# A change to a kernel

A Trainium2 kernel in raw Bass. Each change is traced through the code before it is run; then its result is given, and at the end why.

## The inputs

From the reference program:

~~~python
D_MODEL = 1024
BATCH = 1
SEQ = 512
DEPTH = 1
D_FF = 2816
RMS_EPS = 1e-6
N_DIR = 2
D_HYENA = 512
HYENA_ORDER = 2
HYENA_BANDS = 16
HYENA_EMB = 2 * HYENA_BANDS + 1
HYENA_FFN = 64
HYENA_MIN_DECAY = abs(math.log(1e-2)) / 1.5
HYENA_MAX_DECAY = abs(math.log(1e-2)) / 0.3
FILTER_EPS = 1e-6
D_RWKV = 512
RWKV_HEAD = 64
RWKV_HEADS = D_RWKV // RWKV_HEAD
DECAY_LORA = 64
AAA_LORA = 64
GATE_LORA = 160
GN_EPS = 64e-5
N_HY_IN = 3 * D_HYENA
N_RW_IN = 3 * D_RWKV + N_DIR * (DECAY_LORA + AAA_LORA) + GATE_LORA
N_GATE = 2 * D_MODEL
N_IN = N_HY_IN + N_RW_IN + N_GATE
DEPTH_2 = 2
N_A = DEPTH_2 // 2
N_B = DEPTH_2 - N_A
A_HEADS = 8
A_QK_DIM = D_MODEL // 2 // A_HEADS
A_V_DIM = D_MODEL // A_HEADS
A_QK_W = A_HEADS * A_QK_DIM
A_V_W = A_HEADS * A_V_DIM
A_IN_WIDTH = 2 * A_QK_W + A_V_W + 2 * A_HEADS + A_V_W
A_CHUNK = 128
B_HEADS = 8
B_Q_LORA = 384
B_KV_LORA = 256
B_NOPE = 128
B_ROPE = 64
B_V = 128
B_QBLOCK = 128
ROPE_THETA = 10000.0
D_FF_2 = 4 * D_MODEL
EPS = 1e-6
def setup_inputs(seed=0):
    out = dict(first_inputs(seed))
    for name, value in second_inputs(seed + 1).items():
        if name != "x":
            out[name + "_2"] = value
    return out
def setup_inputs(seed=0):
    import zlib
    import numpy as np
    out = dict(_drawn_inputs(seed))
    spreads = {}
    factors = {'rw_w2': 3.657,
     'rw_k_k': 5.124,
     'rw_k_a': 3.487,
     'rw_ln_w': 4.85,
     'rw_ln_b': 8.0,
     'ffn2_norm': 3.066,
     'norm_g_2': 3.071,
     'a_head_g_2': 8.0,
     'kv_ada_b_2': 3.66,
     'kv_norm_g_2': 8.0,
     'kv_latent_g_2': 8.0,
     'b_q_latent_g_2': 8.0}
    for name, (base, spread) in spreads.items():
        noise = np.random.default_rng([zlib.crc32(name.encode()), seed]).standard_normal(out[name].shape)
        drawn = base * np.exp(spread * noise) if base else spread * noise
        out[name] = __import__('jax').numpy.asarray(drawn.astype(out[name].dtype))
    for name, factor in factors.items():
        out[name] = (out[name] * factor).astype(out[name].dtype)
    return out
~~~

## The kernel

This version passes the check below. Parts that the changes do not touch are left out, as marked.

~~~python
import math
from contextlib import ExitStack
import numpy as np
import concourse.bass as bass
from concourse import mybir
F32 = mybir.dt.float32
F32R = mybir.dt.float32r
ACT = mybir.ActivationFunctionType
ALU = mybir.AluOpType
AX = mybir.AxisListType
P = 128
D = 1024
L = 512
DT = D // P
TT = L // P
D_FF = 2816
# ... lines 17 to 26 left out
CH = 64
# ... lines 28 to 32 left out
A_HEADS = 8
A_QK = 64
A_IN = 3088
B_HEADS = 8
Q_LORA = 384
KV_LORA = 256
NOPE = 128
# ... lines 40 to 59 left out
for _name, _rows, _ in VECTORS:
# ... lines 61 to 64 left out
ROW_TILES = -(-_at // P)
# ... lines 66 to 68 left out
    def __init__(self, sem):
        self.sem, self.n = sem, 0
# ... lines 71 to 74 left out
MOST_SEMAPHORES = 30
# ... lines 76 to 84 left out
                def _(pool):
                    pool.sem_clear(range(first, last + 1))
# ... lines 87 to 92 left out
        sem = stack.enter_context(nc.semaphore(name))
# ... lines 94 to 96 left out
def opened(nc, stack, tag, n=MOST_SEMAPHORES):
    Semaphores.room(nc, n)
    sb = lambda name, shape: stack.enter_context(nc.sbuf_tensor(f"{tag}_{name}", shape, F32))
    pb = lambda name, shape: stack.enter_context(nc.psum_tensor(f"{tag}_{name}", shape, F32))
    sem = lambda name: Semaphores.take(nc, stack, f"{tag}_{name}")
    return sb, pb, sem
def col_at(t, c):
    return t[:, bass.ds(c, 1)]
def col(e, name, i=0, parts=P, base=0):
    c = COL[name] + i
    return e.cols[base:base + parts, c:c + 1]
def load_constants(nc, e, I):
    with ExitStack() as s:
        sb, pb, sem = opened(nc, s, "init")
        rows = sb("rows", [P, ROW_TILES, P])
# ... lines 112 to 115 left out
        block = s.enter_context(nc.Block())
        pieces = []
# ... lines 118 to 133 left out
        for row, k, width, src in pieces:
# ... lines 135 to 139 left out
        def _(sp):
            xv = I["x"][0].rearrange("(t p) d -> p t d", p=P)
            sp.dma_start(e.ident[:, :], I["c_ident"]).then_inc(tables_in, 16)
            sp.dma_start(e.heads[:, :], I["c_heads"]).then_inc(tables_in, 16)
            for t in range(TT):
                sp.dma_start(xin[:, t, :], xv[:, t, :]).then_inc(x_in, 16)
            sp.wait_ge(rows_zero, 1)
            for row, k, width, src in split:
                sp.dma_start(rows[row % P:row % P + k, row // P, 0:width], src).then_inc(rows_in, 16)
        @block.vector
        def _(dve):
            nc.vector.memset(rows[:, :, :], 0.0).then_inc(rows_zero, 1)
            nc.vector.memset(e.ones[:, :], 1.0)
            nc.vector.memset(e.eps[:, :], EPS)
            for k in range(DT):
                dve.wait_ge(x_t, k + 1)
                nc.vector.tensor_copy(e.x[:, k, :], ps[:, k % 4, :]).then_inc(x_c, 1)
            dve.wait_ge(vec_t, 1)
            nc.vector.tensor_copy(e.cols[:, :], ps[:, 4, 0:ROW_TILES * P]).then_inc(vec_c, 1)
# ... lines 159 to 173 left out
def norm_programs(nc, e, sb, pb, sem, src, n, hi, lo, gain, shift=None, scale=None, root=None,
# ... lines 175 to 184 left out
    inv_ready, rs_ready, steps = sem("n_inv"), sem("n_rs"), sem("n_steps")
# ... lines 186 to 217 left out
    st = Steps(steps)
    def dve_sums(eng):
# ... lines 220 to 224 left out
        for k in range(n // 2 + n % 2):
# ... lines 226 to 228 left out
            if 2 * k + 1 < n:
                ins = nc.vector.tensor_tensor(pair[:, k % 2, :], sq[:, 2 * (k % 2), :], sq[:, 2 * (k % 2) + 1, :], ALU.add)
            else:
                ins = nc.vector.tensor_copy(pair[:, k % 2, :], sq[:, 2 * (k % 2), :])
            ins.then_inc(pair_ready, 1)
    def dve_parts(eng):
        if not known:
# ... lines 236 to 238 left out
            nc.vector.reciprocal(rs, rs).then_inc(inv_ready, 1)
            eng.wait_ge(rs_ready, 1)
# ... lines 241 to 263 left out
def cut_programs(nc, e, sb, pb, sem, src, n, hi, lo, scratch=None):
# ... lines 265 to 273 left out
    def act(eng):
        for k in range(n):
            nc.scalar.activation(hi[:, k, :], src[:, k, :], ACT.Copy).then_inc(hi_ready, 1)
# ... lines 277 to 287 left out
class Gemm:
    def __init__(self, w, kt, x, tiles, kind, dst=None, func=ACT.Copy, factor=1.0, gate=None, taps=None,
                 parts=None, side=None):
        self.w, self.kt, self.x, self.tiles, self.kind, self.dst = w, kt, x, tiles, kind, dst
        self.func, self.factor, self.gate, self.taps, self.parts, self.side = func, factor, gate, taps, parts, side
        self.feeds, self.of_tile = None, {}
class Norm:
    def __init__(self, src, n, gain, dst=None, work=None, kind="parts", shift=None, scale=None, gate=None,
                 onto=None, root=None, known=False, fed=None, grown=None):
        self.src, self.n, self.gain, self.dst, self.work, self.kind = src, n, gain, dst, work, kind
        self.shift, self.scale, self.gate, self.onto = shift, scale, gate, onto
        self.root, self.known, self.fed, self.grown = root, known, fed, grown
        if fed is not None:
            fed.feeds = self
class Cut:
    def __init__(self, src, n, dst, fed=None):
# ... lines 304 to 309 stand in the diff
    def __init__(self):
        self.n = 0
    def up(self, by=1):
        self.n += by
        return self.n
def lay_out(steps, ahead=0):
    done, over, act_out, dve_out, uses, merged = (Count() for _ in range(6))
    squares, norms, pieces, grown_even, grown_odd, his, los_dve, los_pool = (Count() for _ in range(8))
# ... lines 318 to 320 left out
    for place, st in enumerate(steps):
# ... lines 322 to 369 left out
        ends = place + 1 == len(steps) or isinstance(steps[place + 1], Gemm)
        st.at_boundary = leads[-1].items[-1] if after_norm and ends else None
        if isinstance(st, Norm):
            if not st.known:
                st.square = [squares.up() for _ in range(st.n)]
                st.order, st.saves = norms.up(), saves.n
                if st.root is not None:
                    saves.up()
            st.g_at = factors
            factors += st.scale is not None or st.gate is not None
# ... lines 380 to 385 stand in the diff
            st.lo_n = [(los_pool if st.on_pool[k] else los_dve).up() for k in range(st.n)]
    return items
def ring_memory(nc, stack, tag):
    return stack.enter_context(nc.sbuf_tensor(f"{tag}_raw", [P, 2, 2 * DT * P], F32))
# ... lines 390 to 392 left out
    st, ks = it.gemm, slice(it.k0, it.k1)
    at = it.gi * L if st.kind == "tokens" else it.js[0] * P
    return st.w.rearrange("(k p) n -> p k n", p=P)[:, ks, at:at + it.wide]
class Ahead:
    def __init__(self, steps, raw, n=2):
        self.steps, self.items, self.raw, self.n = steps, lay_out(steps, n), raw, n
# ... lines 399 to 403 left out
def dense_buffers(nc, stack, tag, raw=None):
    b = Kept()
    b.raw = ring_memory(nc, stack, tag) if raw is None else raw
    b.wh, b.wl = (stack.enter_context(nc.sbuf_tensor(f"{tag}_{n}", [P, 2, 2 * DT * P], F32R)) for n in ("wh", "wl"))
    b.f = stack.enter_context(nc.sbuf_tensor(f"{tag}_f", [P, 4, L], F32))
    b.sq = b.f[:, 0:3, :]
    b.root = stack.enter_context(nc.sbuf_tensor(f"{tag}_sd", [P, 2, P], F32))
    b.g = stack.enter_context(nc.sbuf_tensor(f"{tag}_g", [P, 4, DT], F32))
    return b
def dense(nc, e, tag, steps, buf, guest=None, ahead=None):
# ... lines 414 to 416 left out
    with ExitStack() as s:
        sb, pb, sem = opened(nc, s, tag, 40)
# ... lines 419 to 424 left out
        squared, summed, rooted, inverted, spread = (sem("squared"), sem("summed"), sem("rooted"), sem("inverted"),
                                                     sem("spread"))
# ... lines 427 to 432 stand in the diff
        if with_side:
            widest = max(g.side[1] for g in with_side)
# ... lines 435 to 438 left out
        block = s.enter_context(nc.Block())
# ... lines 440 to 447 left out
        def wait_hi(eng, x, k):
# ... lines 449 to 451 left out
            else:
                eng.wait_ge(hi_out, x.hi_n[k])
# ... lines 454 to 459 left out
        def wait_source(eng, st, k):
# ... lines 461 to 468 left out
            elif isinstance(st, Norm) and st.grown is not None:
                if st.grown.kind == "replace":
                    eng.wait_ge(pieces, st.grown.piece[k])
# ... lines 472 to 492 left out
        def _(pe):
# ... lines 494 to 587 left out
            for st in steps:
                if isinstance(st, Gemm):
                    fed = st.feeds if isinstance(st.feeds, Norm) else None
# ... lines 591 to 615 left out
        def _(act):
            def upper(it):
# ... lines 618 to 625 left out
                nc.scalar.activation(slot(wh, it), slot(raw, it), ACT.Copy).then_inc(hi_ready, 1)
            def square(st, k):
# ... lines 628 to 630 left out
                nc.scalar.activation(sq[:, st.square[k] % 3, :], st.src[:, k, :], ACT.Square).then_inc(squared, 1)
            def take_out(it):
# ... lines 633 to 655 left out
                elif st.kind == "tokens":
                    for t in range(TT):
                        act.wait_ge(tile_done, it.done[t])
                        nc.scalar.activation(st.dst[:, t, it.gi * L:(it.gi + 1) * L], ps[:, t, :], ACT.Copy)\
                            .then_inc(act_out, 1)
                if isinstance(st.feeds, Norm):
                    for j in it.js:
                        square(st.feeds, j)
# ... lines 664 to 671 stand in the diff
                    else:
                        nc.scalar.activation(st.dst[0][:, k, :], st.work[:, k, :], ACT.Identity,
                                             bias=st.shift[:, k:k + 1]).then_inc(hi_out, 1)
                else:
                    wait_source(act, st, k)
                    nc.scalar.activation(st.dst[0][:, k, :], st.src[:, k, :], ACT.Copy).then_inc(hi_out, 1)
            def root(st):
                act.wait_ge(summed, st.square[-1])
                nc.scalar.activation(sd[:, 0, :], sums[:, 0:P], ACT.Sqrt, bias=e.eps[:, 0:1], scale=1.0 / (st.n * P))\
# ... lines 681 to 686 left out
            for st in steps:
# ... lines 688 to 696 left out
                if isinstance(st, Norm) and not st.known:
                    if st.fed is None:
                        for k in range(st.n):
                            square(st, k)
                    if started == 0:
                        upper(items[0])
# ... lines 703 to 709 stand in the diff
                            upper(items[0])
                if isinstance(st, Norm) and st.root is not None and not st.known:
                    act.wait_ge(pieces, st.piece[-1])
                    nc.scalar.activation(st.root, rs[:, :], ACT.Copy).then_inc(saved, 1)
# ... lines 714 to 716 left out
                elif st.at_boundary and following(st.at_boundary):
                    upper(following(st.at_boundary))
        @block.vector
        def _(dve):
            st_ = Steps(steps_done)
            def then(ins):
                dve.wait_ge(steps_done, st_.mark(ins))
# ... lines 724 to 772 left out
            def side_half(st, i):
# ... lines 774 to 776 left out
                for kk in range(DT // 2):
                    k = i % 2 * (DT // 2) + kk
                    if k == 0:
                        if st.side_at + i // 2 > 0:
                            dve.wait_ge(side_sum, st.side_at + i // 2)
                        ins = nc.vector.tensor_scalar(acc[:, 0:cols], sraw[:, kk, 0:cols], cond[:, k:k + 1], None, ALU.mult)
                    else:
                        dve.wait_ge(side_step, DT // 2 * half + kk)
                        ins = nc.vector.scalar_tensor_tensor(acc[:, 0:cols], sraw[:, kk, 0:cols], cond[:, k:k + 1],
                                                             acc[:, 0:cols], ALU.mult, ALU.add)
                    ins.then_inc(side_step, 1)
# ... lines 788 to 795 left out
            def second_part(st, k):
                dve.wait_ge(hi_out, st.hi_n[k])
                hi, lo = (d[:, k, :] for d in st.dst)
                src = st.work[:, k, :] if isinstance(st, Norm) else st.src[:, k, :]
                if st.shift is None:
                    nc.vector.tensor_tensor(lo, src, hi.bitcast(F32), ALU.subtract).then_inc(lo_dve, 1)
# ... lines 802 to 804 left out
            def factors(st):
                g = buf.g[:, st.g_at, 0:st.n]
                if st.scale is not None:
                    then(nc.vector.scalar_tensor_tensor(g, st.scale, 1.0, st.gain, ALU.add, ALU.mult))
                elif st.gate is not None:
                    then(nc.vector.tensor_tensor(g, st.gate, st.gain, ALU.mult))
                else:
                    g = st.gain
                return g
# ... lines 814 to 819 stand in the diff
                    by = st.root
                else:
# ... lines 822 to 824 left out
                for k in range(st.n):
                    gk = g[:, k:k + 1]
                    if st.kind == "onto":
                        nc.vector.scalar_tensor_tensor(st.src[:, k, :], st.src[:, k, :], gk, by, ALU.mult, ALU.mult)\
                            .then_inc(pieces, 1)
                        if k % 2 == 1:
                            dve.wait_ge(pieces, st.piece[k - 1])
                            nc.vector.tensor_tensor(st.onto[:, k - 1, :], st.onto[:, k - 1, :], st.src[:, k - 1, :],
                                                    ALU.add).then_inc(grown_even, 1)
                    else:
                        out = st.work if st.kind == "parts" else st.dst
                        nc.vector.scalar_tensor_tensor(out[:, k, :], st.src[:, k, :], gk, by, ALU.mult, ALU.mult)\
                            .then_inc(pieces, 1)
# ... lines 838 to 842 left out
            for st in steps:
# ... lines 844 to 857 left out
                        owed = st
                    continue
# ... lines 860 to 866 stand in the diff
                if st.kind == "parts":
                    for k in range(st.n):
# ... lines 869 to 873 left out
                elif st.at_boundary and following(st.at_boundary):
# ... lines 875 to 878 left out
        def _(pool):
# ... lines 880 to 887 left out
            def second_part(st, k):
                pool.wait_ge(hi_out, st.hi_n[k])
                hi, lo = (d[:, k, :] for d in st.dst)
                src = st.work[:, k, :] if isinstance(st, Norm) else st.src[:, k, :]
                nc.gpsimd.tensor_tensor(lo, src, hi.bitcast(F32), ALU.subtract).then_inc(lo_pool, 1)
            for st in steps:
# ... lines 894 to 903 left out
                elif st.kind == "onto":
                    for k in range(1, st.n, 2):
                        pool.wait_ge(pieces, st.piece[k])
# ... lines 907 to 912 left out
def two_parts(nc, stack, name, n):
    return [stack.enter_context(nc.sbuf_tensor(f"{name}_{p}", [P, n, L], F32R)) for p in ("hi", "lo")]
# ... lines 915 to 924 left out
def normed(nc, e, src, n, x, gain, shift=None, scale=None, root=None, known=False):
# ... lines 926 to 928 left out
def load_tables(nc, tag, pairs):
    with ExitStack() as s:
        sb, pb, sem = opened(nc, s, tag)
        loaded = sem("loaded")
        block = s.enter_context(nc.Block())
        @block.sync
        def _(sp):
            for dst, src in pairs:
                sp.dma_start(dst, src).then_inc(loaded, 16)
            sp.wait_ge(loaded, 16 * len(pairs))
def position_order():
    return np.concatenate([np.arange(0, L, 2), np.arange(1, L, 2)])
def shape_tables():
# ... lines 942 to 984 left out
    inv = (10000.0 ** (-np.arange(32, dtype=f32).astype(np.float64) / 32)).astype(f32)
# ... lines 986 to 994 left out
        z_ready, y_ready, sin_ready, steps = sem("f_z"), sem("f_y"), sem("f_sin"), sem("f_steps")
        st = Steps(steps)
# ... lines 997 to 1026 left out
        def then(dve, ins):
            dve.wait_ge(steps, st.mark(ins))
# ... lines 1029 to 1056 left out
def hyena_spectra(nc, e, h2, filt, cos, sin, spec):
    with ExitStack() as s:
        sb, pb, sem = opened(nc, s, "hys")
# ... lines 1060 to 1071 left out
        inv_ready, rs_ready, k_done, k_out = sem("inv_ready"), sem("rs_ready"), sem("k_done"), sem("k_out")
        even_out, scaled = sem("even_out"), sem("scaled")
        steps = sem("steps")
        block = s.enter_context(nc.Block())
        N = 2 * TT
        @block.tensor
        def _(pe):
            for o in range(2):
# ... lines 1080 to 1091 left out
                for j in range(4):
                    m = o * 4 + j
                    part, f = j // 2, j % 2
# ... lines 1095 to 1163 left out
        def _(pool):
            for o in range(2):
                pool.wait_ge(rs_ready, o + 1)
                for j in range(4):
                    for i in range(2):
                        pool.wait_ge(k_out, 2 * (o * 4 + j) + i + 1)
                        d = spec[:, o, j // 2, 2 * i + j % 2, :]
                        nc.gpsimd.tensor_tensor(d, d, rs[:, 1, :], ALU.mult).then_inc(scaled, 1)
# ... lines 1172 to 1178 left out
    source, gate, result = (v, x1), (x1, x2), (x1, z2)
    with ExitStack() as s:
        sb, pb, sem = opened(nc, s, "hyl")
# ... lines 1182 to 1193 left out
        back_ready, o_done, o_out, gated = sem("back"), sem("o_done"), sem("o_out"), sem("gated")
        arrived = sem("arrived")
        block = s.enter_context(nc.Block())
        @block.sync
        def _(sp):
            ahead.load(sp, arrived)
            ahead.arrive(sp, arrived)
# ... lines 1201 to 1343 left out
    norm = Norm(e.x[:, :, :], DT, columns(e, "mix_norm", DT), dst=h, work=floats(e, 0, DT), root=e.root[:, :], known=True)
    steps = [norm, Gemm(I["w_in"][:, 0:N_HY], DT, h, n, "copy", dst=u, parts=norm,
                        taps=(lambda j: uc[:, j, :], at("hy_conv_w", n), at("hy_conv_w", 0), at("hy_conv_w", 2 * n),
                              at("hy_conv_b", 0)))]
# ... lines 1348 to 1360 left out
def rwkv_features(nc, e, I, rkv, lora, lw, a, g, kk, bonus):
    r, k, v = rkv[:, 0:RT, :], rkv[:, RT:2 * RT, :], rkv[:, 2 * RT:3 * RT, :]
    us = lora
    WD, AD, GD = 0, 1, 2
    rest = N_RW - MU_ROWS * P
    with ExitStack() as s:
        sb, pb, sem = opened(nc, s, "rwf")
# ... lines 1368 to 1377 left out
        kks_ready, sq_ready, n_done, n_root, steps = sem("kks"), sem("sq"), sem("n_done"), sem("n_root"), sem("steps")
        rk_ready, b_done, b_out = sem("rk"), sem("b_done"), sem("b_out")
        block = s.enter_context(nc.Block())
        @block.sync
        def _(sp):
            sp.dma_start(w2[:, :], I["rw_w2"].rearrange("d r c -> (d r) c")).then_inc(loaded, 16)
            sp.dma_start(a2[:, :], I["rw_a2"].rearrange("d r c -> (d r) c")).then_inc(loaded, 16)
            sp.dma_start(g2[:, :], I["rw_g2"][0:P, :]).then_inc(loaded, 16)
            sp.dma_start(g2b[:, :], I["rw_g2"][P:P + rest, :]).then_inc(loaded, 16)
# ... lines 1387 to 1436 left out
        def _(pool):
            for c in range(RT):
                nc.gpsimd.tensor_scalar(kks[:, c, :], k[:, c, :], col(e, "rw_k_k", c), None, ALU.mult)\
                    .then_inc(kks_ready, 1)
# ... lines 1441 to 1443 left out
            def then(ins):
                dve.wait_ge(steps, st.mark(ins))
# ... lines 1446 to 1466 left out
QL = 128
# ... lines 1468 to 1479 left out
        sb, pb, sem = opened(nc, s, "rws", 45)
# ... lines 1481 to 1495 left out
        logs_done, exps_done, kd_done, scaled, steps = (sem("logs_done"), sem("exps_done"), sem("kd_done"),
                                                        sem("scaled"), sem("steps"))
# ... lines 1498 to 1505 left out
        block = s.enter_context(nc.Block())
# ... lines 1507 to 1519 left out
        def _(sp):
            sp.dma_start(reset[:, :], I["c_reset"]).then_inc(loaded, 16)
            sp.dma_start(scan_mask[:, :, :], I["c_scan"].rearrange("p (d t) -> p d t", d=2)).then_inc(loaded, 16)
            sp.dma_start(levels[:, :, :], I["c_levels"].rearrange("p (k t) -> p k t", t=CH)).then_inc(loaded, 16)
# ... lines 1524 to 1746 left out
            def then(ins):
                dve.wait_ge(steps, st.mark(ins))
# ... lines 1749 to 1904 left out
def rwkv_group_norm(nc, e, y, bonus, g, ahead):
    with ExitStack() as s:
        sb, pb, sem = opened(nc, s, "rwn")
# ... lines 1908 to 1910 left out
        inv_ready, rs_ready, steps, arrived = sem("inv"), sem("rs_ready"), sem("steps"), sem("arrived")
        block = s.enter_context(nc.Block())
        @block.sync
        def _(sp):
            ahead.load(sp, arrived)
            ahead.arrive(sp, arrived)
        @block.tensor
        def _(pe):
            for c in range(RT):
                if c >= 2:
                    pe.wait_ge(cen_ready, c - 1)
                nc.tensor.matmul(ps[:, c % 2, :], e.heads[:, :], y[:, c, :], start=True, stop=True).then_inc(m_done, 1)
            for c in range(RT):
                pe.wait_ge(sq_ready, c + 1)
                if c >= 2:
                    pe.wait_ge(inv_ready, c - 1)
                nc.tensor.matmul(pv[:, c % 2, :], e.heads[:, :], sq[:, c, :], start=True, stop=True).then_inc(v_done, 1)
        @block.scalar
        def _(act):
            for c in range(RT):
                act.wait_ge(cen_ready, c + 1)
                nc.scalar.activation(sq[:, c, :], cen[:, c, :], ACT.Square).then_inc(sq_ready, 1)
            for c in range(RT):
                act.wait_ge(inv_ready, c + 1)
                nc.scalar.activation(rs[:, c, :], rs[:, c, :], ACT.Sqrt).then_inc(rs_ready, 1)
# ... lines 1936 to 1938 left out
            def then(ins):
                dve.wait_ge(steps, st.mark(ins))
# ... lines 1941 to 1966 left out
        sb, pb, sem = opened(nc, s, "columns")
        summed = sem("summed")
        block = s.enter_context(nc.Block())
        n, mu = MU_ROWS + 1, COL["rw_mu"]
        @block.scalar
        def _(act):
            nc.scalar.activation(e.cond[:, :], e.cols[:, COL["c_2"]:COL["c_2"] + DT], ACT.Silu)
        @block.vector
        def _(dve):
            nc.vector.tensor_tensor(e.shift_keep[:, :], e.cols[:, mu:mu + n], e.cols[:, mu + n:mu + 2 * n],
                                    ALU.add).then_inc(summed, 1)
            dve.wait_ge(summed, 1)
            nc.vector.tensor_scalar(e.shift_keep[:, :], e.shift_keep[:, :], -1.0, 1.0, ALU.mult, ALU.add)
def mlstm_gates(nc, e, I, h, rows, ccol, cosr, sinr, beside, behind):
    H = A_HEADS
    def programs(sb, pb, sem, links):
# ... lines 1983 to 1987 left out
        inv = sb("inv", [P, 1])
# ... lines 1989 to 1991 left out
        r_ready, abs_ready, c_ready, steps = sem("g_r"), sem("g_abs"), sem("g_c"), sem("g_steps")
        st = Steps(steps)
# ... lines 1994 to 1996 left out
        def sync(sp, at):
# ... lines 1998 to 2005 left out
            sp.dma_start(inv[:, :], I["c_invfreq"]).then_inc(angles_in, 16)
# ... lines 2007 to 2019 left out
        def act(eng, at):
            if at == first:
                eng.wait_ge(loaded, 32)
                nc.scalar.activation(wh[:, :, :], raw[:, :, :], ACT.Copy).then_inc(hi_ready, 1)
# ... lines 2024 to 2029 left out
            if at == first + 2:
# ... lines 2031 to 2033 left out
                nc.scalar.activation(f[:, :], pg[32:32 + H, :], ACT.Copy).then_inc(act_done, 1)
# ... lines 2035 to 2047 left out
        def then(dve, ins):
            dve.wait_ge(steps, st.mark(ins))
        def dve(eng, at):
# ... lines 2051 to 2067 left out
            if at == first + 3:
# ... lines 2069 to 2072 left out
                then(eng, nc.vector.tensor_tensor_scan(M[:, :], zeros[:, :], ig[:, :], 0.0, ALU.add, ALU.max))
                nc.vector.tensor_tensor(m[:, :], F[:, :], M[:, :], ALU.add).then_inc(dve_done, 1)
                nc.vector.tensor_scalar(rows[:, 0, :], M[:, :], -1.0, None, ALU.mult).then_inc(dve_done, 1)
# ... lines 2076 to 2082 stand in the diff
        sel, causal = sb("sel", [H, H, P]), sb("causal", [P, P])
        dT, pT = sb("dT", [P, 3, L]), sb("pT", [P, 3, L])
        negM, floor, den = sb("negM", [P, 3, L]), sb("floor", [P, 3, L]), sb("den", [P, 2, L])
        sq = sb("sq", [P, 2, L])
        pm, pe_, pS, pn, pd = (pb("pm", [P, L]), pb("pe", [P, L]), pb("pS", [P, 2, L]),
                               pb("pn", [P, 2, L]), pb("pd", [P, 2, L]))
        loaded, rows_done, rows_out, s_done = sem("loaded"), sem("rows_done"), sem("rows_out"), sem("s_done")
        arg_ready, d_ready, p_ready, p_masked = sem("arg"), sem("d_ready"), sem("p_ready"), sem("p_masked")
# ... lines 2091 to 2096 stand in the diff
        def _(sp):
            sp.dma_start(sel[:, :, :], I["c_sel"].rearrange("k (h p) -> k h p", h=H)).then_inc(loaded, 16)
            sp.dma_start(causal[:, :], I["c_causal"]).then_inc(loaded, 16)
            ahead.load(sp, arrived)
            ahead.arrive(sp, arrived)
        @block.tensor
        def _(pe):
# ... lines 2104 to 2109 left out
            def mean(h):
                pe.wait_ge(squared, 2 * h + 1)
# ... lines 2112 to 2114 left out
            def scores(n):
# ... lines 2116 to 2119 left out
                nc.tensor.matmul(pS[:, n % 2, j * P:L], qk[hs, H // 2 + h // 2, j * P:(j + 1) * P],
                                 qk[hs, h // 2, j * P:L], start=True, stop=True).then_inc(s_done, 1)
# ... lines 2122 to 2125 left out
            for n, (h, j) in enumerate(units):
# ... lines 2127 to 2133 left out
                if j == 0 and h >= 2:
                    pe.wait_ge(out_done, h - 1)
                    pe.wait_ge(squared, 2 * (h - 1))
# ... lines 2137 to 2144 left out
        def _(act):
            def take_rows(h):
# ... lines 2147 to 2149 left out
                nc.scalar.activation(negM[:, h % 3, :], pm[:, :], ACT.Copy).then_inc(rows_out, 1)
                nc.scalar.activation(floor[:, h % 3, :], pe_[:, :], ACT.Copy).then_inc(rows_out, 1)
            def take_sum(h):
# ... lines 2153 to 2156 left out
                nc.scalar.activation(sq[:, h % 2, :], pn[:, h % 2, :], ACT.Square).then_inc(squared, 1)
                nc.scalar.activation(out[:, h, :], pn[:, h % 2, :], ACT.Copy).then_inc(squared, 1)
            take_rows(0)
            for n, (h, j) in enumerate(units):
                act.wait_ge(arg_ready, n + 1)
                nc.scalar.activation(dT[:, n % 3, j * P:L], dT[:, n % 3, j * P:L], ACT.Exp).then_inc(d_ready, 1)
                if j == 0 and h > 0:
# ... lines 2164 to 2169 stand in the diff
            st = Steps(steps)
            def then(ins):
                dve.wait_ge(steps, st.mark(ins))
# ... lines 2173 to 2177 left out
            def finish(h):
                dve.wait_ge(steps, st.n)
                dve.wait_ge(mean_done, h + 1)
                nc.vector.scalar_tensor_tensor(inv[:, h, :], pd[:, h % 2, :], 1.0 / P, den[:, h % 2, :],
                                               ALU.mult, ALU.add).then_inc(out_done, 1)
# ... lines 2183 to 2189 stand in the diff
                    dve.wait_ge(rows_out, 2 * h + 2)
                if n >= 3:
                    dve.wait_ge(p_ready, n - 2)
                nc.vector.tensor_scalar(dT[:, n % 3, j * P:L], negM[:, h % 3, j * P:L], ccol[:, j, h:h + 1], 0.0,
# ... lines 2194 to 2196 left out
            for n, (h, j) in enumerate(units):
# ... lines 2198 to 2206 left out
                    floored(h - 1)
                if j == 3 and h > 0:
# ... lines 2209 to 2219 stand in the diff
            for n, (h, j) in enumerate(units):
# ... lines 2221 to 2250 stand in the diff
    st.mark(nc.vector.tensor_tensor(t2, p2, sn, ALU.mult))
    st.mark(nc.vector.tensor_tensor(t3, p2, cs, ALU.mult))
# ... lines 2253 to 2259 left out
def mla_keys_a(nc, e, I, h, before, ckv, cosr, sinr, kr, early):
    with ExitStack() as s:
        sb, pb, sem = opened(nc, s, "ka")
        raw = sb("raw", [P, 2, DT, P])
        wh, wl = (s.enter_context(nc.sbuf_tensor(f"ka_{n}", [P, 4, DT, P], F32R)) for n in ("wh", "wl"))
# ... lines 2265 to 2268 left out
        done, steps = sem("done"), sem("steps")
        first = before(sb, pb, sem)
        block = s.enter_context(nc.Block())
        block.gpsimd(first.pool)
        @block.sync
        def _(sp):
# ... lines 2275 to 2283 left out
            for dst, src in early:
                sp.dma_start(dst, src).then_inc(early_in, 16)
            sp.wait_ge(early_in, 16 * len(early))
        @block.tensor
        def _(pe):
            for k in range(first.count):
                first.wait_part(pe, k)
            for j in range(4):
                pe.wait_ge(lo_ready, j + 1)
                three_passes(nc, ps[:, j, :], lambda k: wh[:, j, k, :], lambda k: wl[:, j, k, :],
                             lambda k: h[0][:, k, :], lambda k: h[1][:, k, :], DT).then_inc(done, 1)
        def upper(act, j):
            act.wait_ge(loaded[j % 2], 32 if j < 2 else 48)
            nc.scalar.activation(wh[:, j, :, :], raw[:, j % 2, :, :], ACT.Copy).then_inc(hi_ready, 1)
# ... lines 2298 to 2302 left out
        def _(act):
            first.act[0](act)
            first.act[1](act)
            for j in range(4):
                upper(act, j)
            for j in range(2):
                act.wait_ge(done, j + 3)
                nc.scalar.activation(ckv[:, j, :], ps[:, 2 + j, :], ACT.Copy)
        @block.vector
        def _(dve):
            first.dve[0](dve)
            first.dve[1](dve)
            for j in range(4):
                lower(dve, j)
            st = Steps(steps)
            dve.wait_ge(done, 2)
            rotate(nc, dve, steps, st, ps[0:32, 0, :], ps[0:32, 1, :], cosr, sinr, 32,
                   t1[:, :], t2[:, :], t3[:, :], t4[:, :])
            nc.vector.tensor_tensor(kr[0:32, :], t1[:, :], t2[:, :], ALU.subtract)
            nc.vector.tensor_tensor(kr[32:64, :], t3[:, :], t4[:, :], ALU.add)
def mla_queries(nc, e, I, cq, before, cosr, sinr, qn, qr):
    H, KT = B_HEADS, Q_LORA // P
    with ExitStack() as s:
        sb, pb, sem = opened(nc, s, "qb")
        raw = sb("raw", [P, KT, H, NOPE + ROPE])
        rope = sb("rope", [P, KT, 2, H, 32])
        wh, wl = (s.enter_context(nc.sbuf_tensor(f"qb_{n}", [P, KT, H, NOPE], F32R)) for n in ("wh", "wl"))
# ... lines 2330 to 2333 left out
        hi_ready, lo_ready, r_done, steps = sem("hi_ready"), sem("lo_ready"), sem("r_done"), sem("steps")
        first = before(sb, pb, sem)
        block = s.enter_context(nc.Block())
        @block.sync
        def _(sp):
            sp.dma_start(raw[:, :, :, :], I["b_w_q_b_2"][0].rearrange("(k p) (h n) -> p k h n", p=P, h=H))\
                .then_inc(loaded, 16)
        @block.gpsimd
        def _(pool):
            pool.wait_ge(loaded, 16)
            for k in range(KT):
                for half in range(2):
                    at = NOPE + 32 * half
                    nc.gpsimd.tensor_copy(rope[:, k, half, :, :], raw[:, k, :, at:at + 32]).then_inc(sorted_, 1)
            first.pool(pool)
# ... lines 2349 to 2366 left out
        def _(act):
            first.act[0](act)
            act.wait_ge(loaded, 16)
            for k in range(KT):
                ins = nc.scalar.activation(wh[:, k, :, :], raw[:, k, :, 0:NOPE], ACT.Copy)
            ins.then_inc(hi_ready, 1)
            act.wait_ge(sorted_, 2 * KT)
            nc.scalar.activation(rh[:, :, :, :, :], rope[:, :, :, :, :], ACT.Copy).then_inc(hi_ready, 1)
            first.act[1](act)
            for h in range(H):
                act.wait_ge(n_done, h + 1)
                nc.scalar.activation(qn[:, h, :], pn[:, h % 2, :], ACT.Copy).then_inc(n_out, 1)
        @block.vector
        def _(dve):
            first.dve[0](dve)
            dve.wait_ge(hi_ready, 1)
            for k in range(KT):
                ins = nc.vector.tensor_tensor(wl[:, k, :, :], raw[:, k, :, 0:NOPE], wh[:, k, :, :].bitcast(F32),
# ... lines 2385 to 2400 left out
def mla_attention(nc, e, I, qn, qr, kn, kr, v, out, ahead):
    H = B_HEADS
    scale = (NOPE + ROPE) ** -0.5
    with ExitStack() as s:
        sb, pb, sem = opened(nc, s, "at")
        mask = sb("mask", [P, P])
        mx, nm, total, inv = (sb(n, [P, 3]) for n in ("mx", "nm", "total", "inv"))
# ... lines 2408 to 2411 left out
        out_done, steps, arrived = sem("out_done"), sem("steps"), sem("arrived")
        block = s.enter_context(nc.Block())
# ... lines 2414 to 2416 left out
        def _(sp):
            sp.dma_start(mask[:, :], I["c_causal_row"]).then_inc(loaded, 16)
            ahead.load(sp, arrived)
            ahead.arrive(sp, arrived)
# ... lines 2421 to 2459 left out
            def then(ins):
                dve.wait_ge(steps, st.mark(ins))
# ... lines 2462 to 2515 left out
def mla_keys_values_b(nc, e, raw_k, raw_v, c, before, kn, v):
    H = B_HEADS
    with ExitStack() as s:
        sb, pb, sem = opened(nc, s, "kvb")
# ... lines 2520 to 2524 left out
        block = s.enter_context(nc.Block())
# ... lines 2526 to 2549 left out
        def _(act):
            first.act[0](act)
            nc.scalar.activation(kh[:, :, :, :], raw_k[:, :, :, :], ACT.Copy).then_inc(hi_ready, 1)
            first.act[1](act)
            nc.scalar.activation(vh[:, :, :, :], raw_v[:, :, :, :], ACT.Copy).then_inc(hi_ready, 1)
            for n in range(N):
                act.wait_ge(done, n + 1)
                t, half = (n - H) % TT, (n - H) // TT
                dst = kn[:, n, :] if n < H else v[:, t, half * 512:(half + 1) * 512]
                nc.scalar.activation(dst, ps[:, n % 4, :], ACT.Copy).then_inc(taken, 1)
        @block.vector
        def _(dve):
            first.dve[0](dve)
            for i, (raw, wh, wl) in enumerate(((raw_k, kh, kl), (raw_v, vh, vl))):
                dve.wait_ge(hi_ready, i + 1)
                nc.vector.tensor_tensor(wl[:, :, :, :], raw[:, :, :, :], wh[:, :, :, :].bitcast(F32), ALU.subtract)\
                    .then_inc(lo_ready, 1)
                if i == 0:
                    first.dve[1](dve)
def mla_mixer(nc, e, I, cosr, sinr, cq, y):
    H = B_HEADS
# ... lines 2571 to 2573 left out
    with ExitStack() as s2:
        part = lambda name, shape: s2.enter_context(nc.sbuf_tensor(f"mla_{name}", shape, F32))
# ... lines 2576 to 2580 left out
        mla_keys_a(nc, e, I, hk, normed(nc, e, e.x, DT, hk, lambda k: col(e, "kv_norm_g_2", k),
                                        shift=lambda k: e.kvada[:, k:k + 1],
# ... lines 2583 to 2593 left out
def mlp_steps(e, I, l, y, h, fed, sides=(None, None)):
    part = lambda i: e.ada[:, l, i * DT:(i + 1) * DT]
    gain = lambda i: columns(e, "norm_g_2", DT, (4 * l + i) * DT)
# ... lines 2597 to 2601 left out
    norm = Norm(e.x[:, :, :], DT, gain(2), dst=h, work=t, shift=part(3), scale=part(4), grown=mixed)
# ... lines 2603 to 2606 left out
    after = Norm(y, DT, gain(3), kind="onto", gate=part(5), onto=e.x[:, :, :], fed=down1)
    return [mixed, norm, up0, down0, up1, down1, after], after
def store_output(nc, e, out):
    with ExitStack() as s:
        sb, pb, sem = opened(nc, s, "store")
        rows = sb("rows", [P, TT, D])
        ps = pb("ps", [P, 4, L])
        turned, taken, stored = sem("turned"), sem("taken"), sem("stored")
        block = s.enter_context(nc.Block())
        @block.tensor
        def _(pe):
            for n in range(2 * TT):
                t, half = n // 2, n % 2
                if n >= 4:
                    pe.wait_ge(taken, n - 3)
                for i in range(4):
                    last = nc.tensor.transpose(ps[:, n % 4, i * P:(i + 1) * P],
                                               e.x[:, 4 * half + i, t * P:(t + 1) * P], e.ident[:, :])
                last.then_inc(turned, 1)
        @block.scalar
        def _(act):
            for n in range(2 * TT):
                t, half = n // 2, n % 2
                act.wait_ge(turned, n + 1)
                nc.scalar.activation(rows[:, t, half * 512:(half + 1) * 512], ps[:, n % 4, :], ACT.Copy)\
                    .then_inc(taken, 1)
        @block.sync
        def _(sp):
            for t in range(TT):
                sp.wait_ge(taken, 2 * t + 2)
                sp.dma_start(out[0, t * P:(t + 1) * P, :], rows[:, t, :]).then_inc(stored, 16)
            sp.wait_ge(stored, 16 * TT)
def program(nc, I, out):
    with ExitStack() as s:
# ... lines 2641 to 2645 left out
        e.ident, e.ones, e.heads = keep("ident", [P, P]), keep("ones", [P, P]), keep("heads", [P, P])
# ... lines 2647 to 2653 left out
        s.enter_context(nc.sbuf_tensor("arena", [P, 2 * D_FF // P * L], F32))
# ... lines 2655 to 2658 left out
        def side(w, at, n, dst, bias, cols=3 * P):
# ... lines 2660 to 2662 left out
        def feed_forward(h, tag, first, sides, **sums):
            up = Gemm(I[f"{tag}_w_gu"], DT, h, 2 * D_FF // P, "swiglu", dst=ff, parts=first, side=sides[0])
# ... lines 2665 to 2680 left out
        H = A_HEADS
        qk, og = floats(e, 8, H), floats(e, 16, H)
        v, y = floats(e, 24, 8).rearrange("p a n -> p (a n)").rearrange("p (t n) -> p t n", t=TT), floats(e, 32, H)
        with ExitStack() as s2:
# ... lines 2685 to 2699 left out
            norm = Norm(x, DT, columns(e, "norm_g_2", DT), dst=h, work=t, shift=e.ada[:, 0, 0:DT],
# ... lines 2701 to 2703 left out
            ml_v = Gemm(w[:, 2 * H * A_QK:2 * H * A_QK + H * P], DT, h, 2 * TT, "tokens", dst=v)
            ml_og = Gemm(w[:, at:at + H * P], DT, h, H, "copy", dst=og, func=ACT.Sigmoid)
            rows = floats(e, 42, 2)[0:H, :, :]
            ccol = e.root[:, 0:TT * H].rearrange("p (t h) -> p t h", h=H)
            cosr, sinr = floats(e, 40, 1)[:, 0, :], floats(e, 41, 1)[:, 0, :]
            along = mlstm_gates(nc, e, I, h, rows, ccol, cosr, sinr, ml_qk, down)
            ring = ring_memory(nc, s2, "ring")
            mixing = Ahead([cut_z, hy_gate, hy_out, cut_y, rw_gate, rw_out, cut_m, mix_out] + steps +
                           [final, norm, ml_qk, ml_v, ml_og], ring)
            hyena_branch(nc, e, I, h, buf, z2, ring, lambda ahead: rwkv_group_norm(nc, e, yw, bonus, g, ahead), mixing)
# ... lines 2714 to 2731 stand in the diff
            h = two_parts(nc, s2, "h_mla", DT)
            cut_h = Cut(y, B_HEADS, h)
            mla_out = Gemm(I["b_w_out_2"][0], B_HEADS, h, DT, "copy", dst=y, parts=cut_h)
            mlp, _ = mlp_steps(e, I, 1, y, h, mla_out)
            steps = [cut_h, mla_out] + mlp
            ahead = Ahead(steps, ring_memory(nc, s2, "mlp1"))
            attention(ahead)
            dense(nc, e, "mlp1", steps, buf(s2, "mlp1", ahead.raw), ahead=ahead)
# ... lines 2740 to 2753 left out
~~~

## The check

Each version is built for the chip and then run in the instruction-level simulator with its race detector on. The run must end, and the outputs must be finite and agree with the reference within bounds. A version can fail by a data race, a semaphore race, a deadlock, NaN or inf, wrong values, a read of memory that it has not written, or a refusal by the build. The simulator fills memory that was never written with NaN and refuses most reads of bytes that still belong to an earlier tile.

## Change 1, to the kernel above

~~~diff
--- before.py
+++ after.py
@@ -304,6 +304,10 @@
         self.src, self.n, self.dst, self.fed, self.kind, self.shift = src, n, dst, fed, "parts", None
         if fed is not None:
             fed.feeds = self
+class Heads:
+    def __init__(self, src, n, ready, gain, inv, gate, dst):
+        self.src, self.n, self.ready, self.gain, self.inv, self.gate, self.dst = src, n, ready, gain, inv, gate, dst
+        self.kind, self.shift, self.fed, self.work = "parts", None, None, src
 class Item:
     pass
 class Count:
@@ -380,6 +384,8 @@
             st.piece = [pieces.up() for _ in range(st.n)]
             if st.kind == "onto":
                 st.added = [(grown_odd if k % 2 else grown_even).up() for k in range(st.n)]
+        if isinstance(st, Heads):
+            st.piece = {k: pieces.up() for k in range(st.ready, st.n)}
         if st.kind == "parts":
             st.hi_n = [his.up() for _ in range(st.n)]
             st.on_pool = [k % 2 == 1 and st.shift is None for k in range(st.n)]
@@ -427,6 +433,7 @@
         pieces, grown_even, grown_odd = sem("pieces"), sem("grown_even"), sem("grown_odd")
         hi_out, lo_dve, lo_pool, saved, steps_done = (sem("hi_out"), sem("lo_dve"), sem("lo_pool"), sem("saved"),
                                                       sem("steps"))
+        head_inverted, head_rooted = sem("head_inverted"), sem("head_rooted")
         with_side = [g for g in gemms if g.side]
         loads_earlier = e.side_loads
         e.side_loads += sum(len(g.items) for g in with_side)
@@ -664,8 +671,17 @@
                 elif st.feeds is not None:
                     for j in it.js:
                         first_part(st.feeds, j)
+            def head_roots(st):
+                for k in range(st.ready, st.n):
+                    if k >= st.n - 2:
+                        act.wait_ge(head_inverted, k - st.n + 3)
+                    nc.scalar.activation(st.inv[:, k, :], st.inv[:, k, :], ACT.Sqrt).then_inc(head_rooted, 1)
             def first_part(st, k):
-                if isinstance(st, Norm):
+                if isinstance(st, Heads):
+                    if k >= st.ready:
+                        act.wait_ge(pieces, st.piece[k])
+                    nc.scalar.activation(st.dst[0][:, k, :], st.src[:, k, :], ACT.Copy).then_inc(hi_out, 1)
+                elif isinstance(st, Norm):
                     act.wait_ge(pieces, st.piece[k])
                     if st.shift is None:
                         nc.scalar.activation(st.dst[0][:, k, :], st.work[:, k, :], ACT.Copy).then_inc(hi_out, 1)
@@ -703,7 +719,13 @@
                     root(st)
                 elif started == 0 and not isinstance(st, Norm):
                     upper(items[0])
-                if st.kind == "parts" and (isinstance(st, Norm) or st.fed is None):
+                if isinstance(st, Heads):
+                    for k in range(st.ready):
+                        first_part(st, k)
+                    head_roots(st)
+                    for k in range(st.ready, st.n):
+                        first_part(st, k)
+                elif st.kind == "parts" and (isinstance(st, Norm) or st.fed is None):
                     for k in range(st.n):
                         first_part(st, k)
                         if started == 0 and isinstance(st, Norm) and st.known and k == st.n // 2 - 1:
@@ -814,6 +836,18 @@
             def inverse(st):
                 dve.wait_ge(rooted, st.order)
                 nc.vector.reciprocal(sd[:, 1, :], sd[:, 0, :]).then_inc(inverted, 1)
+            def gate_heads(st):
+                def gated(k):
+                    dve.wait_ge(head_rooted, k - st.ready + 1)
+                    d = st.src[:, k, :]
+                    then(nc.vector.scalar_tensor_tensor(d, d, st.gain(k), st.inv[:, k, :], ALU.mult, ALU.mult))
+                    nc.vector.tensor_tensor(d, d, st.gate[:, k, :], ALU.mult).then_inc(pieces, 1)
+                for k in range(st.ready, st.n - 2):
+                    gated(k)
+                for k in (st.n - 2, st.n - 1):
+                    nc.vector.reciprocal(st.inv[:, k, :], st.inv[:, k, :]).then_inc(head_inverted, 1)
+                for k in (st.n - 2, st.n - 1):
+                    gated(k)
             def pieces_of(st):
                 g = factors(st)
                 if st.known:
@@ -860,7 +894,9 @@
                 known = isinstance(st, Norm) and st.known
                 if started == 0 and not known:
                     lower(items[0])
-                if isinstance(st, Norm):
+                if isinstance(st, Heads):
+                    gate_heads(st)
+                elif isinstance(st, Norm):
                     pieces_of(st)
                 if started == 0 and known:
                     lower(items[0])
@@ -2076,7 +2112,7 @@
         G.sync, G.pe, G.act, G.dve = sync, pe, act, dve
         return G
     return programs
-def mlstm_heads(nc, e, I, qk, v, rows, ccol, out, inv, ahead):
+def mlstm_heads(nc, e, I, qk, v, rows, ccol, out, inv, og, ready, ahead):
     H = A_HEADS
     with ExitStack() as s:
         sb, pb, sem = opened(nc, s, "mh")
@@ -2091,6 +2127,8 @@
         used, head_done, abs_ready, out_done, steps = (sem("used"), sem("head_done"), sem("abs"),
                                                        sem("out_done"), sem("steps"))
         squared, mean_done, arrived = sem("squared"), sem("mean_done"), sem("arrived")
+        inverted, inv_rooted = sem("inverted"), sem("inv_rooted")
+        first_gated = (ready + 2) * TT + 1
         block = s.enter_context(nc.Block())
         units = [(h, j) for h in range(H) for j in range(TT)]
         @block.sync
@@ -2164,6 +2202,9 @@
                     take_sum(h - 1)
                 if j == 2 and h + 1 < H:
                     take_rows(h + 1)
+                if (h, j) == (ready + 2, 0):
+                    act.wait_ge(inverted, ready)
+                    nc.scalar.activation(inv[:, 0:ready, :], inv[:, 0:ready, :], ACT.Sqrt).then_inc(inv_rooted, 1)
             take_sum(H - 1)
         @block.vector
         def _(dve):
@@ -2183,7 +2224,15 @@
             def invert(h, j):
                 part = inv[:, h, j * P:(j + 1) * P]
                 dve.wait_ge(out_done, h + 1)
-                nc.vector.reciprocal(part, part)
+                ins = nc.vector.reciprocal(part, part)
+                if j == TT - 1:
+                    ins.then_inc(inverted, 1)
+            def gated(k):
+                dve.wait_ge(inv_rooted, 1)
+                dve.wait_ge(squared, 2 * k + 2)
+                d = out[:, k, :]
+                then(nc.vector.scalar_tensor_tensor(d, d, col(e, "a_head_g_2", k), inv[:, k, :], ALU.mult, ALU.mult))
+                then(nc.vector.tensor_tensor(d, d, og[:, k, :], ALU.mult))
             def argument(n):
                 h, j = units[n]
                 if j == 0:
@@ -2209,11 +2258,10 @@
                     finish(h - 1)
                 if h > 1:
                     invert(h - 2, j)
+                if n >= first_gated and (n - first_gated) % 2 == 0 and (n - first_gated) // 2 < ready:
+                    gated((n - first_gated) // 2)
             floored(H - 1)
             finish(H - 1)
-            for h in (H - 2, H - 1):
-                for j in range(TT):
-                    invert(h, j)
         @block.gpsimd
         def _(pool):
             pool.wait_ge(loaded, 32)
@@ -2221,30 +2269,6 @@
                 pool.wait_ge(p_ready, n + 1)
                 diag = pT[:, n % 3, j * P:(j + 1) * P]
                 nc.gpsimd.tensor_tensor(diag, diag, causal[:, :], ALU.mult).then_inc(p_masked, 1)
-def head_norm_gate(nc, e, hh, inv, og):
-    n = A_HEADS
-    with ExitStack() as s:
-        sb, pb, sem = opened(nc, s, "hn")
-        rs_ready, normed_ = sem("rs_ready"), sem("normed")
-        block = s.enter_context(nc.Block())
-        @block.scalar
-        def _(act):
-            for k in range(n):
-                nc.scalar.activation(inv[:, k, :], inv[:, k, :], ACT.Sqrt).then_inc(rs_ready, 1)
-        @block.vector
-        def _(dve):
-            for k in range(n):
-                dve.wait_ge(rs_ready, k + 1)
-                nc.vector.scalar_tensor_tensor(hh[:, k, :], hh[:, k, :], col(e, "a_head_g_2", k), inv[:, k, :],
-                                               ALU.mult, ALU.mult).then_inc(normed_, 1)
-                if k % 2 == 1:
-                    dve.wait_ge(normed_, k)
-                    nc.vector.tensor_tensor(hh[:, k - 1, :], hh[:, k - 1, :], og[:, k - 1, :], ALU.mult)
-        @block.gpsimd
-        def _(pool):
-            for k in range(1, n, 2):
-                pool.wait_ge(normed_, k + 1)
-                nc.gpsimd.tensor_tensor(hh[:, k, :], hh[:, k, :], og[:, k, :], ALU.mult)
 def rotate(nc, dve, steps, st, p1, p2, cosr, sinr, parts, t1, t2, t3, t4):
     cs, sn = cosr[0:parts, :], sinr[0:parts, :]
     st.mark(nc.vector.tensor_tensor(t1, p1, cs, ALU.mult))
@@ -2714,18 +2738,18 @@
             with ExitStack() as s3:
                 dense(nc, e, "mix", mixing.steps, buf(s3, "mix", ring), along, mixing)
             inv = floats(e, 0, H)
-            cut_h = Cut(y, H, h)
-            ml_out = Gemm(I["a_w_out_2"][0], H, h, DT, "copy", dst=y, parts=cut_h)
+            ready = H // 2
+            heads = Heads(y, H, ready, lambda k: col(e, "a_head_g_2", k), inv, og, h)
+            ml_out = Gemm(I["a_w_out_2"][0], H, h, DT, "copy", dst=y, parts=heads)
             mlp, last = mlp_steps(e, I, 0, y, h, ml_out, [ada(1, 32 + 8 * i, 8, 2 * P) for i in range(2)])
             norm = Norm(x, DT, columns(e, "norm_g_2", DT, 4 * DT), dst=h, work=t, shift=e.ada[:, 1, 0:DT],
                         scale=e.ada[:, 1, DT:2 * DT], grown=last, root=e.root[:, :])
             cq = floats(e, 32, Q_LORA // P)
             q_a = Gemm(I["b_w_q_a_2"][0], DT, h, Q_LORA // P, "copy", dst=cq, parts=norm)
-            steps = [cut_h, ml_out] + mlp + [norm, q_a]
+            steps = [heads, ml_out] + mlp + [norm, q_a]
             with ExitStack() as s3:
                 ahead = Ahead(steps, ring)
-                mlstm_heads(nc, e, I, qk, v, rows, ccol, y, inv, ahead)
-                head_norm_gate(nc, e, y, inv, og)
+                mlstm_heads(nc, e, I, qk, v, rows, ccol, y, inv, og, ready, ahead)
                 dense(nc, e, "mlp0", steps, buf(s3, "mlp0", ahead.raw), ahead=ahead)
         attention = mla_mixer(nc, e, I, cosr, sinr, cq, y)
         with ExitStack() as s2:
~~~

### Trace

1. Hunks in order.
- `Heads`: new step class, kind "parts", `shift`, `fed` None, `work = src`.
- `lay_out`: `st.piece` for k in `ready..n-1`.
- `dense`: semaphores `head_inverted`, `head_rooted`.
- ACT: `head_roots`, a `Heads` arm in `first_part`, a `Heads` arm in the step loop.
- DVE: `gate_heads` (in place on `src` and `inv`, reads `gate`), called in the step loop.
- `mlstm_heads`: parameters `og`, `ready`; semaphores `inverted`, `inv_rooted`; one ACT Sqrt on `inv[:, 0:ready, :]`; DVE `gated(k)`; final inverts of heads 6, 7 removed.
- `head_norm_gate` and its call removed; `heads` replaces `cut_h` in `program`.

2. Numbers: H = 8, TT = 4, so 32 units; `ready = H // 2` = 4; `first_gated = (4 + 2) * 4 + 1` = 25. The condition fires at n = 25, 27, 29, 31 for k = 0, 1, 2, 3. All four fit inside the loop, the last at n = 31, (7, 3).

3. Which heads get a reciprocal, and exactly once? `if h > 1: invert(h - 2, j)` covers head 0 at n = 8..11, head 3 at n = 20..23, head 4 at 24..27, head 5 at 28..31. Heads 6 and 7 lose their trailing loop. `gate_heads` does `for k in (st.n - 2, st.n - 1): nc.vector.reciprocal(...)`, that is 6 and 7, while `range(st.ready, st.n - 2)` gates 4 and 5 without one. Each head is inverted once.

4. ACT Sqrt in `mlstm_heads`. At (6, 0), n = 24, ACT runs `act.wait_ge(inverted, ready)`, value 4. `if j == TT - 1: ins.then_inc(inverted, 1)` gives 1 at n = 11, 2 at 15, 3 at 19, 4 at 23. Does 4 also cover the quarters j = 0..2 that carry no increment? They precede the counted one on VectorE, which the Trainium skill calls strict FIFO with a start held until the pipe empties; the increment fires on completion of the last one. The kernel relies on the same form in `mla_queries`, where only the last `wh` activation increments `hi_ready`. The quarters are covered, and `finish(3)` before them is covered by `dve.wait_ge(out_done, h + 1)`. While the Sqrt runs, DVE writes only `inv[:, 4..]`, disjoint from 0:4.

5. Can that wait and `inv_rooted` form a cycle? DVE at n = 23 needs ACT's Exp of unit 23, already issued before ACT reaches unit 24. ACT's wait for 4 is met by DVE's n = 23. DVE first waits `inv_rooted` at n = 25. ACT reaches the Sqrt after Exp 24 and `take_sum(5)`; head 5 depends on units 20..23, whose DVE work precedes n = 25. `finish(5)` is only at (6, 3), n = 27, after the first gate. Would `take_sum(5)` need it? Its hidden waits are lines 2153-2156. One printed rule for bank reuse is PE's `pe.wait_ge(out_done, h - 1)` at j = 0, which for h = 6 asks for 5, met at n = 23 by `finish(4)`. For h = 7 it asks for 6, met at n = 27. `sq[:, 5 % 2, :]` was last read by `mean(3)`, whose `mean_done` was already required by `finish(3)`. No printed wait makes a cycle.

6. `gated(k)` data. `out[:, k, :]` is written by ACT's Copy with the second `squared` increment of head k, value 2k + 2, and the wait is `dve.wait_ge(squared, 2 * k + 2)`. For k = 3 that is 8, reached at `take_sum(3)` at n = 16. PE's mean uses `sq`, not `out`. The multiply by `inv` then the multiply by `og` is a same-engine read after write; the Trainium skill warns that this is stale without a semaphore. `then(...)` waits on `steps` between them. `finish` reads `st.n` when it is traced, so the added marks shift consistently. `og` is complete from the preceding `mix` block.

7. Operands: `col(e, "a_head_g_2", k)` is [P, 1] SBUF fp32, `inv` and `out` are SBUF [P, 512], all starting at partition 0. No quadrant mismatch and no PSUM. The ACT Sqrt over [P, 4, 512] has 2048 free elements of SBUF, below the 64K bound.

8. Arena: `inv` is slots 0..7, `qk` 8..15, `og` 16..23, `v` 24..31, `y` 32..39. The new in-block gating touches 0..3, 16..19 and 32..35; the attention reads `qk` and `v`. No overlap. No buffer grows.

9. `dense`, ACT side. `started == 0 and not isinstance(st, Norm)` does `upper(items[0])`, and DVE's matching `lower(items[0])` precedes `gate_heads`. First parts k = 0..3 read `y` finished in the earlier block. `head_roots`: k = 4, 5 unguarded, inverted in the earlier block; k = 6 waits `head_inverted` 6 - 8 + 3 = 1; k = 7 waits 2.
DVE: `gated(4)` waits `head_rooted` 1, `gated(5)` waits 2, then reciprocals give `head_inverted` 1 and 2, then `gated(6)` waits 3, `gated(7)` waits 4. The order alternates with no cycle: ACT 4, 5; DVE 4, 5, recip 6, 7; ACT 6, 7; DVE 6, 7.

10. `pieces`: `st.piece` is {4: 1, 5: 2, 6: 3, 7: 4}. DVE increments once per `gated`, in the order 4, 5, 6, 7. Later norms take 5 onwards, and DVE walks `steps` in the same order. ACT's `first_part` waits `st.piece[k]` for k >= 4. Is `mixed` shifted correctly? Its pieces come from the same `Count`, so yes.

11. `hi_out`: ACT issues k = 0..3 then 4..7, matching `hi_n` 1..8. Lower parts: DVE takes 0, 2, 4, 6 and Pool takes 1, 3, 5, 7, through `hi_out` >= `hi_n[k]`. For k = 5 Pool reads `y[:, 5, :]` written by DVE; ACT waited on `pieces` before its increment, so the order is transitive. `src = ... else st.src[:, k, :]` resolves for `Heads`. Pool on k = 1, 3 while DVE gates 4..7 touches other slices. In `gated`, `then(...)` separates the in-place pair.

12. Output over input: `ml_out` has `dst=y`, and `heads` reads `y`. Every output tile contracts over all eight k, so a finished tile implies that all high and low parts were made, hence all reads of `y`, `inv` and `og`. Later uses of the slots follow that chain.

13. Attributes: `Heads` has no `known`, `root` or `scale`. The printed accesses are behind `isinstance(st, Norm)`; `st.shift is None` finds the attribute; `st.feeds` is never set to a `Heads` since `fed` is None. Lines 322-369, 449-451 and 894-903 are not printed; nothing printed singles out `Cut`.

14. Semaphores: `mh` shows 16 names, with some lines left out, plus two, with `opened` asking for 30. `dense` asks for 40 and shows 13 plus two; the rest is not printed, so the total cannot be formed. The new names do not collide with `inverted` or `rooted` of `dense`.

15. Removed block: its `rs_ready` and `normed` waits go with it. The values are unchanged: sqrt of the reciprocal, times gain, times gate, once per head (0..3 in `mh`, 4..7 in `mlp0`).

16. No fault is found. The riskiest new access is the single ACT Sqrt over `inv[:, 0:4, :]` against sixteen quarter reciprocals, closed by `act.wait_ge(inverted, ready)` with the increment on j = 3. Next is the ACT/DVE exchange on heads 6 and 7, closed by `act.wait_ge(head_inverted, k - st.n + 3)`. What remains is the unprinted semaphore budget and `lay_out` lines. The forecast is that the version passes.

Verdict before the run: it passes the check (chance of passing: 88 in 100).

### Result

The version passed the check. It also gave the right result on a Trainium2 chip.

## Why change 1 passed

A near version deadlocked:

~~~text
DeadlockException: Deadlock detected!
simulate(): machine quiescent with 68 timeline(s) still parked — deadlock:
  core 0 I-16344: parked on SemWait { wait: SyncWait { sync_type: semaphore, id: 173, ant_name: Some("mlp0_lo_ready"), wait_mode: sem_ge_imm, wait_value: Some(2), wait_reg: None }, receive_overhead_ns: 0 }
  core 0 I-16429: parked on SemWait { wait: SyncWait { sync_type: semaphore, id: 154, ant_name: Some("mlp0_hi_out"), wait_mode: sem_ge_imm, wait_value: Some(5), wait_reg: None }, receive_overhead_ns: 29 }
~~~

From that version to this one:

~~~diff
--- before.py
+++ after.py
@@ -386,5 +386,5 @@
                 st.added = [(grown_odd if k % 2 else grown_even).up() for k in range(st.n)]
         if isinstance(st, Heads):
-            st.piece = [pieces.up() for _ in range(st.n)]
+            st.piece = {k: pieces.up() for k in range(st.ready, st.n)}
         if st.kind == "parts":
             st.hi_n = [his.up() for _ in range(st.n)]
~~~

The easiest place to break was the numbering of `pieces` for the half-finished `Heads` step. `gate_heads` increments `pieces` once per head for k = 4, 5, 6, 7 only: four increments. The dictionary over `range(st.ready, st.n)` numbers them 1 to 4, and ACT waits only under `if k >= st.ready:`, so promise and increments agree, and later norms count on from 5.

The near version called `pieces.up()` for all eight heads, so `st.piece[4]` was 5. ACT made the high parts of heads 0 to 3, bringing `hi_out` to 4, then needed `pieces` >= 5 for head 4. Only `gate_heads` could raise it before the next step, and it stops at 4. The message shows a wait on `mlp0_hi_out` for 5, exactly head 4's high part, never made. The parked `mlp0_lo_ready` wait for 2 is likely downstream; the message names neither its engine nor its cause. The `pieces` wait is not among the printed lines and is derived from the code.

The deciding rule comes from the code: every number that `.up()` takes in `lay_out`, up to one that an engine waits for as a semaphore value, needs one real increment. The exchange on heads 6 and 7 also closes, since ACT roots 4 and 5 without a wait, and DVE issues the reciprocals of 6 and 7 before it gates either of them.

The trace in hindsight. The forecast was right. Steps 9 and 10 decided it: step 10 set `{4: 1, 5: 2, 6: 3, 7: 4}` beside one increment per `gated`, which is the very count the near version got wrong. The recounts hold: gating at n = 25, 27, 29, 31; `inverted` reaching 4 at n = 23; 16 and 13 printed semaphore names, plus two each. Step 5 left lines 2153-2156 open, step 13 left lines 322-369, 449-451 and 894-903, and step 14 left the semaphore total; the pass settles that these neither deadlock nor stop the build. Step 4 leaned on the pipe emptying between VectorE operations, though its closing line is the completion increment of the last quarter.

To carry over. When a step is split so that only some of its tiles are still processed in a block, check that the planned semaphore numbers are taken for exactly the tiles whose instructions increment, starting with the first waited tile.
